# A change to a kernel

A Trainium2 kernel in Tile for eight cores. Each change is traced through the code before it is run; then its result is given, and at the end why.

## The inputs

From the reference program:

~~~python
D_MODEL = 1024
BATCH = 1
SEQ = 1024
DEPTH = 2
LRU_WIDTH = D_MODEL
LRU_BLOCKS = 8
LRU_BLOCK = LRU_WIDTH // LRU_BLOCKS
CONV_WIDTH = 4
LRU_C = 8.0
HEAD_DIM = 64
N_Q_HEADS = D_MODEL // HEAD_DIM
N_KV_HEADS = 2
GQA_GROUP = N_Q_HEADS // N_KV_HEADS
ATTN_WIDTH = N_Q_HEADS * HEAD_DIM
KV_WIDTH = N_KV_HEADS * HEAD_DIM
WINDOW = 128
REL_BUCKETS = 32
REL_MAX_DIST = 128
CHUNK = 128
GMLP_WIDTH = 2 * D_MODEL
GMLP_GROUPS = 8
GMLP_GROUP_DIM = GMLP_WIDTH // GMLP_GROUPS
EPS = 1e-6
N_EVEN = (DEPTH + 1) // 2
N_ODD = DEPTH // 2
IN_A_SPLITS = (LRU_WIDTH, LRU_WIDTH, ATTN_WIDTH, KV_WIDTH, KV_WIDTH, ATTN_WIDTH)
IN_A_WIDTH = sum(IN_A_SPLITS)
OUT_A_WIDTH = LRU_WIDTH + ATTN_WIDTH
IN_C_WIDTH = 3 * GMLP_WIDTH
kernel_name = "hybrid_rglru_swa_sink_chunked_gmlp"
~~~

The reference program's inputs, by name, type and shape, before any split over the cores:

~~~text
x: bfloat16 [1, 1024, 1024]
norm_a: bfloat16 [1, 1024]
w_in_a: bfloat16 [1, 1024, 4352]
conv_w: bfloat16 [1, 4, 1024]
conv_b: bfloat16 [1, 1024]
gate_a_w: bfloat16 [1, 8, 128, 128]
gate_a_b: bfloat16 [1, 1024]
gate_x_w: bfloat16 [1, 8, 128, 128]
gate_x_b: bfloat16 [1, 1024]
lru_lambda: bfloat16 [1, 1024]
q_norm_g: bfloat16 [1, 64]
k_norm_g: bfloat16 [1, 64]
sinks: bfloat16 [1, 16]
w_out_a: bfloat16 [1, 2048, 1024]
rel_bias: bfloat16 [32, 16]
norm_c: bfloat16 [1, 1024]
w_in_c: bfloat16 [1, 1024, 6144]
ln_v_g: bfloat16 [1, 2048]
ln_v_b: bfloat16 [1, 2048]
spatial_w: bfloat16 [1, 8, 128, 128]
spatial_b: bfloat16 [1, 8, 128]
w_out_c: bfloat16 [1, 2048, 1024]
~~~

## The kernel

This version passes the check below.

~~~python
import math
import numpy as np
import ml_dtypes
from concourse import mybir
import concourse.bass as bass
from concourse.replica_groups import get_cc_xor_peer_info
BF = mybir.dt.bfloat16
F32 = mybir.dt.float32
F16 = mybir.dt.float16
ALU = mybir.AluOpType
ACT = mybir.ActivationFunctionType
AX = mybir.AxisListType
EPS = 1e-6
GROUPS = [list(range(8))]
EIGHT = ("core_a", "core_b", "hbm")
def input_shard_spec():
    return {
        "conv_w": (None, None, EIGHT),
        "conv_b": (None, EIGHT),
        "gate_a_w": (None, EIGHT, None, None),
        "gate_a_b": (None, EIGHT),
        "gate_x_w": (None, EIGHT, None, None),
        "gate_x_b": (None, EIGHT),
        "lru_lambda": (None, EIGHT),
        "ln_v_g": (None, "hbm"),
        "ln_v_b": (None, "hbm"),
        "spatial_w": (None, "hbm", None, None),
        "spatial_b": (None, "hbm", None),
    }
def _tables():
    ident = np.eye(128, dtype=np.float32)
    anti = ident[::-1]
    causal = np.triu(np.ones((128, 128), np.float32))
    consts = np.concatenate([ident, anti, causal], 1)
    w = np.arange(384)
    dist = w - 127
    ok = (dist >= 0) & (dist < 128)
    d = np.where(ok, dist, 0)
    df = np.maximum(d, 1).astype(np.float32)
    large = 16 + (np.log(df / np.float32(16)) / np.float32(math.log(8.0)) * 16).astype(np.int32)
    bucket = np.where(d < 16, d, np.minimum(large, 31))
    hot = np.zeros((33, 384), np.float32)
    hot[bucket[ok], w[ok]] = -1.0
    hot[32, ~ok] = -1.0
    first = np.zeros((8, 1), np.float32)
    first[0] = 1e9
    return consts.astype(ml_dtypes.bfloat16), hot.astype(ml_dtypes.bfloat16), first
def kernel(tc, ins, outs):
    nc = tc.nc
    out = outs[0]
    ins = {k: v[:] for k, v in ins.items()}
    consts_np, hot_np, first_np = _tables()
    consts_d = nc.inline_tensor(consts_np, name="tab_consts")
    hot_d = nc.inline_tensor(hot_np, name="tab_hot")
    first_d = nc.inline_tensor(first_np, name="tab_first")
    V, S, T, P = nc.vector, nc.scalar, nc.tensor, nc.gpsimd
    with tc.sbuf_pool(name="per", bufs=1) as per:
        def st(shape, dt, name):
            return per.tile(shape, dt, name=name)
        stream = []
        DATA = mybir.DependencyInfo(mybir.DependencyClass.Sync, mybir.DependencyReason.DATA)
        def load(dst, src, after=None):
            i = nc.sync.dma_start(out=dst, in_=src)
            if len(stream) >= 4:
                tc.add_manual_dep(i.ins, stream[-4].ins.name, DATA, reason="throttle")
            if after is not None:
                tc.add_manual_dep(i.ins, after.ins.name, DATA, reason="behind the gather")
            stream.append(i)
        E = mybir.EngineType
        man = tc.manual_schedule(engines={E.PE, E.DVE, E.Activation, E.Pool, E.SP})
        man.__enter__()
        x_own = st([128, 1024], BF, "x_own")
        xr = ins["x"][0]
        for arm in tc.SwitchCoreId([E.SP], n=128):
            row = arm.logical % 8 * 128
            nc.sync.dma_start(out=x_own[:], in_=xr[row:row + 128, :])
        woa = [per.tile([128, 2, 1024], BF, name=f"woa{i}", tag=f"woa{i}") for i in range(8)]
        def wslot(name, i):
            return per.tile([128, 8, 512], BF, name=name, tag=f"wic{i}")
        wts = st([128, 4, 128], BF, "wts")
        brow = st([128, 4, 128], BF, "brow")
        ncg = st([128, 8], F32, "ncg")
        ident = st([128, 384], BF, "ident")
        recvL = st([128, 8, 128], BF, "recvL")
        recvA = st([128, 8, 128], BF, "recvA")
        I128 = ident[:, 0:128]
        J128 = ident[:, 128:256]
        causT = ident[:, 256:384]
        S.dma_start(out=ident[:], in_=consts_d[:])
        zero = st([128, 512], BF, "zero")
        V.memset(zero[:], 0.0)
        ready = st([128, 1], F32, "ready")
        S.activation(ready[:], zero[:, 0:1], ACT.Sqrt)
        pool_a_cm = tc.sbuf_pool(name="pa", bufs=1)
        pa = pool_a_cm.__enter__()
        ps_cm = tc.psum_pool(name="psa", bufs=1)
        ps = ps_cm.__enter__()
        def at(shape, dt, name, bufs=1, tag=None):
            return pa.tile(shape, dt, name=name, bufs=bufs, tag=tag or name)
        def bank(dt=F32):
            return ps.tile([128, 512 if dt == F32 else 1024], dt, name="s", tag="s", bufs=4)
        def wide():
            return ps.tile([128, 1024], F32, name="w", tag="w", bufs=2)
        hT = [at([128, 2, 8, 128], F16, f"hT{q}") for q in range(4)]
        kvx = at([128, 384], F16, "kvx")
        recvG = at([128, 8, 128], BF, "recvG")
        coll = tc.collective(replica_groups=GROUPS, shared_outs=[*(t[:] for t in hT), recvL[:], recvG[:], kvx[:]], sems=7, stream="a")
        cc = coll.__enter__()
        w_in = ins["w_in_a"][0].rearrange("(k p) n -> p k n", p=128)
        wkv = at([128, 8, 256], BF, "wkv")
        for q in range(2):
            load(wkv[:, q * 4:q * 4 + 4, :], w_in[:, q * 4:q * 4 + 4, 3072:3328])
        pid = nc.sync.partition_id()
        par = pid % 2
        pm = at([128, 1], F32, "pm")
        wq = [wslot("wq0", 8), wslot("wq1", 0)]
        wa = at([128, 3, 8, 128], BF, "wa")
        def load_q(n, parts, after=None):
            for q in parts:
                load(wq[n][:, 2 * q:2 * q + 2], w_in[:, 2 * q:2 * q + 2, 2048 + n * 512:2560 + n * 512], after)
        def load_a(i, off, after=None):
            load(wa[:, i], w_in[:, :, bass.ds(pid * 128 + off, 128)], after)
        load_q(0, [0, 1])
        load_a(0, 0)
        prm = at([128, 24], BF, "prm")
        nat = at([8, 128], BF, "nat")
        S.dma_start(out=nat[:], in_=ins["norm_a"][0].rearrange("(k p) -> k p", p=128))
        S.dma_start(out=prm[:, 23:24], in_=ins["lru_lambda"].rearrange("o p -> p o"))
        relb = at([33, 16], BF, "relb")
        hot = at([33, 384], BF, "hot")
        V.memset(relb[32:33, :], -1e9)
        P.dma_start(out=relb[0:32, :], in_=ins["rel_bias"])
        P.dma_start(out=hot[:], in_=hot_d[:])
        gw = at([128, 256], BF, "gw")
        gqk = at([128, 2, 64], BF, "gqk")
        P.dma_start(out=gqk[:, 0], in_=ins["q_norm_g"].broadcast_to([128, 64]))
        P.dma_start(out=gqk[:, 1], in_=ins["k_norm_g"].broadcast_to([128, 64]))
        prf = at([128, 8], F32, "prf")
        epst = st([128, 3], F32, "epst")
        V.memset(epst[:, 2:3], -0.5)
        six = st([128, 1], F32, "six")
        V.memset(six[:], 1.0 / 16)
        V.memset(epst[:, 0:1], EPS)
        V.memset(epst[:, 1:2], 64 * EPS)
        pna = bank()
        warm = wide()
        for i in range(11):
            T.matmul(warm[:, 0:512], lhsT=zero[:, 0:128], rhs=zero[:], start=True, stop=True)
            if i == 7:
                T.matmul(pna[:, 0:8], lhsT=nat[:], rhs=I128[0:8, 0:8], start=True, stop=True)
        def norm_rows(x):
            sq = at([128, 1024], BF, "sq", 1, "t2k")
            ssx = at([128, 2], F32, "ssx")
            rsx = at([128, 1], F32, "rsx")
            S.activation(sq[:, 0:512], x[:, 0:512], ACT.Square, accum_out=ssx[:, 0:1])
            V.tensor_tensor_reduce(sq[:, 512:1024], x[:, 512:1024], x[:, 512:1024], 1.0, 1024 * EPS, ALU.mult, ALU.add, ssx[:, 1:2])
            S.activation(rsx[:], ssx[:, 0:1], ACT.Sqrt, bias=ssx[:, 1:2])
            V.reciprocal(rsx[:], rsx[:])
            return rsx
        def norm_diag(rsx):
            dgx = at([128, 128], BF, "dgx")
            V.tensor_scalar(dgx[:], I128, rsx[:], None, ALU.mult)
            return dgx
        def norm_mm(x, dgx, pt, q, n):
            for k in range(n):
                kk = q * n + k
                T.matmul(pt[:, k, :], lhsT=x[:, kk * 128:(kk + 1) * 128], rhs=dgx[:], start=(k == 0), stop=(k == n - 1))
        prl = at([128, 16], F32, "prl")
        s2 = at([128, 1], F32, "s2")
        l1 = at([128, 1], F32, "l1")
        l2 = at([128, 1], F32, "l2")
        hba = at([128, 2], F32, "hba")
        gf = at([128, 64], F32, "gf")
        snkf = at([128, 16], F32, "snkf")
        dg = at([128, 4, 128], BF, "dg")
        def derive_lambda():
            V.tensor_copy(prl[:, 15:16], prm[:, 23:24])
            lam = prl[:, 15:16]
            V.tensor_scalar(l1[:], lam, -1.0, None, ALU.mult)
            V.tensor_tensor(l2[:], l1[:], lam, ALU.min)
            S.activation(l2[:], l2[:], ACT.Exp)
            S.activation(l2[:], l2[:], ACT.Ln, bias=1.0)
            S.activation(ready[:], zero[:, 0:1], ACT.Tanh)
        def derive_rates():
            V.scalar_tensor_tensor(s2[:], l1[:], 0.0, l2[:], ALU.max, ALU.add)
            V.tensor_scalar(s2[:], s2[:], -4.0, None, ALU.mult)
        def derive_conv():
            V.tensor_copy(prl[:, 8:15], prm[:, 16:23])
            V.tensor_scalar(hba[:], prl[:, 13:15], 0.5, None, ALU.mult)
            for k in range(4):
                V.tensor_scalar(dg[:, k, :], I128, prl[:, 8 + k:9 + k], None, ALU.mult)
        def derive_late():
            V.tensor_copy(prl[:, 0:8], prm[:, 8:16])
            V.tensor_scalar(snkf[:], snk[:], -1.0, None, ALU.mult)
            V.tensor_copy(ncg[:], prl[:, 0:8])
        hi_o = at([128, 8, 128], F16, "hi_o")
        vt = at([128, 2, 2, 72], F16, "vt")
        V.memset(vt[:, :, :, 64:65], 2.0)
        zaT = at([128, 3 + 1024], BF, "zaT")
        V.memset(zaT[:, 0:3], 0.0)
        rso = norm_rows(x_own)
        for i, nm in enumerate(["conv_b", "gate_a_b", "gate_x_b"]):
            S.dma_start(out=prm[:, 20 + i:21 + i], in_=ins[nm].rearrange("o p -> p o"))
        S.dma_start(out=prm[:, 16:20], in_=ins["conv_w"][0].rearrange("w p -> p w"))
        dgo = norm_diag(rso)
        V.tensor_scalar(prf[:], pna[:, 0:8], 32.0, None, ALU.mult)
        pto = [bank()[:, 0:256].rearrange("p (k t) -> p k t", k=2) for _ in range(4)]
        for q in range(4):
            norm_mm(x_own, dgo, pto[q], q, 2)
            ks = slice(2 * q, 2 * q + 2)
            last_hi = V.tensor_tensor(hi_o[:, ks, :], pto[q], prf[:, ks].unsqueeze(2).broadcast_to([128, 2, 128]), ALU.mult)
            sl = hT[q][:]
            inc = cc.remote_dma_broadcast_einops(sl, hi_o[:, ks, :], remote_sem=cc.sems[q], repeat="R p k t -> S p k R t")
            cc.wait_inc(cc.sems[q], inc, acquire=[sl])
        def queries_mm(pq, n, ks):
            for k in ks:
                T.matmul(pq, lhsT=hi_o[:, k, :], rhs=wq[n][:, k, :], start=(k == 0), stop=(k == 7))
        pf = wide()
        T.matmul(pf[0:16, 0:384], lhsT=relb[:], rhs=hot[:], start=True, stop=True)
        fb = at([16, 384], BF, "fb")
        fd = nc.dram_tensor("bias_rows", [16, 384], BF)
        i16 = at([128, 128], F16, "i16")
        V.tensor_copy(fb[:], pf[0:16, 0:384])
        V.tensor_copy(i16[:], I128)
        load_q(0, [2, 3], last_hi)
        nc.sync.dma_start(out=gw[:, 0:128], in_=ins["gate_a_w"][0, 0])
        nc.sync.dma_start(out=gw[:, 128:256], in_=ins["gate_x_w"][0, 0])
        load_a(1, 1024)
        P.dma_start(out=fd[:], in_=fb[:])
        snk = at([128, 16], BF, "snk")
        P.dma_start(out=snk[:], in_=ins["sinks"][0:1, :].broadcast_to([128, 16]))
        P.dma_start(out=prm[:, 8:16], in_=ins["norm_c"][0].rearrange("(k p) -> p k", p=128))
        wsn = at([128, 4, 128], BF, "wsn")
        nc.sync.dma_start(out=pm[:], in_=first_d[bass.ds(pid, 1), :].broadcast_to([128, 1]))
        bias = at([128, 16, 256], BF, "bias")
        fap = fd[:]
        def load_bias(q):
            load(bias[:, 4 * q:4 * q + 4], bass.AP(fap.tensor, q * 4 * 384, [[1, 128], [384, 4], [1, 256]]))
        load_bias(0)
        load_q(1, [0, 1, 2, 3])
        load_bias(1)
        load_a(2, 3328)
        load_bias(2)
        load_bias(3)
        def bias_mask(q, eng=V):
            eng.tensor_scalar(bias[:, 4 * q:4 * q + 4, 128:256], bias[:, 4 * q:4 * q + 4, 128:256], pm[:], None, ALU.add)
        w_oa = ins["w_out_a"][0].rearrange("(k p) n -> p k n", p=128)
        w_ic = ins["w_in_c"][0].rearrange("(k p) n -> p k n", p=128)
        w_oc = ins["w_out_c"][0].rearrange("(k p) n -> p k n", p=128)
        for i in range(8):
            for q in range(2):
                load(woa[i][:, q], w_oa[:, 2 * i + q])
        wic = {}
        def load_c(nm, slot, base, c):
            t = wslot(f"wc_{nm}{c}", slot)
            wic[nm, c] = t
            for q in range(4):
                load(t[:, 2 * q:2 * q + 2], w_ic[:, 2 * q:2 * q + 2, bass.ds(par * 1024 + base + c * 512, 512)])
        kT = at([128, 2, 256], F16, "kT")
        def norm_sq(src, heads):
            w = heads * 64
            sqk = at([128, 512], F32, "sqk", 1, "t2k") if heads == 8 else at([128, 128], F32, "sqk2")
            S.activation(sqk[:, 0:w], src, ACT.Square)
            return sqk
        def norm_red(sqk, heads):
            w = heads * 64
            ss = at([128, 8], F32, "ss", 2)
            V.tensor_reduce(ss[:, 0:heads], sqk[:, 0:w].rearrange("p (a b) -> p a b", a=heads), AX.X, ALU.add)
            V.tensor_scalar(ss[:, 0:heads], ss[:, 0:heads], 64 * EPS, 2.0 ** -20, ALU.add, ALU.mult)
            P.tensor_tensor(ss[:, 0:heads], ss[:, 0:heads], epst[:, 2:3].broadcast_to([128, heads]), ALU.pow)
            return ss[:, 0:heads].unsqueeze(2).broadcast_to([128, heads, 64])
        def inv_norm(src, heads):
            return norm_red(norm_sq(src, heads), heads)
        def keys_hi(hi):
            pk = bank()
            for k in range(8):
                T.matmul(pk[:, 0:256], lhsT=hi[:, k, :], rhs=wkv[:, k, :], start=(k == 0), stop=(k == 7))
            return pk
        def keys_norm(pk, slot):
            rs = inv_norm(pk[:, 0:128], 2)
            kg = at([128, 2, 64], F32, "kg")
            kvs = at([128, 384], F16, "kvs")
            kh = kvs[:, 0:256].rearrange("p (g a d) -> p g a d", g=2, a=2)
            S.copy(kvs[:, 256:384], pk[:, 128:256])
            V.tensor_tensor(kg[:], pk[:, 0:128].rearrange("p (g d) -> p g d", g=2), gf[:].unsqueeze(1).broadcast_to([128, 2, 64]), ALU.mult)
            V.tensor_tensor(kh, kg[:].unsqueeze(2).broadcast_to([128, 2, 2, 64]), rs[:, :, 0:1].unsqueeze(2).broadcast_to([128, 2, 2, 64]), ALU.mult)
            return kvs, kh
        def keys_t(khs):
            pt = bank()
            for slot, kh in enumerate(khs):
                for g in range(2):
                    T.matmul(pt[:, (g * 2 + slot) * 128:(g * 2 + slot + 1) * 128], lhsT=kh[:, g].rearrange("p a b -> p (a b)"), rhs=J128, start=True, stop=True)
            S.copy(kT[:], pt[:].rearrange("p (g t) -> p g t", g=2))
        def values_t(own, prev):
            pv = bank()
            for c, v in enumerate((own, prev)):
                T.matmul(pv[:, c * 128:(c + 1) * 128], lhsT=J128, rhs=v, start=True, stop=True)
            V.tensor_copy(vt[:, :, :, 0:64], pv[:, 0:256].rearrange("p (c g d) -> p c g d", c=2, g=2))
        qT = [at([128, 4, 128], F16, f"qT{n}") for n in range(2)]
        def queries_norm(pq, rs):
            qh = at([128, 8, 64], F16, "qh")
            V.tensor_tensor(qh[:], pq.rearrange("p (h d) -> p h d", h=8), rs, ALU.mult)
            return qh
        def queries_t(n, qh):
            pt = bank(F16)
            for h in range(4):
                T.transpose(pt[:, h * 128:(h + 1) * 128], qh[:, 2 * h:2 * h + 2].rearrange("p a b -> p (a b)"), i16[:])
            (S.copy if n else V.tensor_copy)(qT[n][:].rearrange("p h t -> p (h t)"), pt[:, 0:512])
        def scores(g):
            sc = wide()
            sv = sc[:].rearrange("p (h j) -> p h j", h=4)
            kg = g // 2
            for b in range(2):
                for h in range(2):
                    hd = 4 * g + 2 * b + h
                    half = slice(64 * h, 64 * h + 64)
                    T.matmul(sv[:, 2 * h + b, :], lhsT=qT[hd // 8][half, hd % 8 // 2, :], rhs=kT[half, kg, :], start=(b == 0), stop=(b == 1))
            return sv
        def softmax_dve(g, sv):
            mx = at([128, 4], F32, "mx", 2)
            es = at([128, 4], F32, "es", 2)
            pe = at([128, 4, 256], BF, "pe", 2)
            hs = slice(4 * g, 4 * g + 4)
            sb = at([128, 4, 256], F32, "sb0", 1, "wkv") if g % 2 == 0 else per.tile([128, 4, 256], F32, name="sb1", tag="wic7")
            for h in range(4):
                V.tensor_tensor_reduce(sb[:, h, :], sv[:, h % 2 * 2 + h // 2, :], bias[:, 4 * g + h, :], 1.0, snkf[:, 4 * g + h:4 * g + h + 1], ALU.add, ALU.min, mx[:, h:h + 1])
            return mx, es, pe, sb, hs
        def softmax_sink(t):
            mx, es, pe, sb, hs = t
            P.tensor_tensor(es[:], mx[:], snkf[:, hs], ALU.subtract)
            return t
        def softmax_exp(t, heads):
            mx, es, pe, sb, hs = t
            for h in heads:
                S.activation(pe[:, h, :], sb[:, h, :], ACT.Exp, bias=mx[:, h:h + 1], scale=-1.0)
        def softmax_end(t):
            mx, es, pe, sb, hs = t
            S.activation(es[:], es[:], ACT.Exp)
            return pe, es
        def softmax_act(t):
            softmax_exp(t, range(4))
            return softmax_end(t)
        def softmax(g, sv):
            return softmax_act(softmax_sink(softmax_dve(g, sv)))
        def probs_mm(g, pe):
            pp = bank(BF)
            for h in range(4):
                for c in range(2):
                    T.transpose(pp[:, (h * 2 + c) * 128:(h * 2 + c + 1) * 128], pe[:, h, c * 128:(c + 1) * 128], I128)
            return pp
        def probs_copy(pp, on_act):
            pT = at([128, 4, 2, 128], BF, "pT", 2)
            (S.copy if on_act else V.tensor_copy)(pT[:].rearrange("p h c q -> p (h c q)"), pp[:])
            return pT
        def probs_t(g, pe, on_act=False):
            return probs_copy(probs_mm(g, pe), on_act)
        def values(g, pT, es):
            values_out(values_mm(g, pT, es))
        def values_mm(g, pT, es):
            kg = g // 2
            po = bank()
            for h in range(4):
                for c in range(2):
                    T.matmul(po[:, h * 72:h * 72 + 65], lhsT=pT[:, h, c, :], rhs=vt[:, c, kg, 0:65], start=(c == 0), stop=(c == 1))
            pov = po[:, 0:288].rearrange("p (h d) -> p h d", h=4)
            rd = at([128, 4], F32, "rd", 2)
            return po, pov, rd, es, g
        def values_out(t):
            po, pov, rd, es, g = t
            V.scalar_tensor_tensor(rd[:], es[:], 2.0, pov[:, :, 64], ALU.mult, ALU.add)
            V.reciprocal(rd[:], rd[:])
            V.tensor_tensor(yb[:, g * 256:(g + 1) * 256].rearrange("p (h d) -> p h d", h=4), pov[:, :, 0:64], rd[:].unsqueeze(2).broadcast_to([128, 4, 64]), ALU.mult)
        xa = at([128, 1024], BF, "xa")
        sg = at([128, 1024], BF, "sg")
        ti = at([128, 1024], F32, "ti")
        aa = at([128, 1024], F32, "aa")
        a2 = at([128, 1024], F32, "a2")
        hbuf = a2
        def zmat(m, hh):
            return zpart(bank(), m, hh, range(8))
        def zpart(p, m, hh, ks):
            for k in ks:
                T.matmul(p[:], lhsT=wa[:, m, k, :], rhs=hT[k // 2][:, k % 2, hh * 4:hh * 4 + 4, :], start=(k == 0), stop=(k == 7))
            return p
        def gate_t(p):
            tg = at([128, 512], F32, "tg", 2)
            S.activation(tg[:], p[:], ACT.Tanh, scale=0.5)
            return tg
        def gate_m(p, tg, hh, dst):
            V.scalar_tensor_tensor(dst[:, hh * 512:(hh + 1) * 512], tg[:], 1.0, p[:], ALU.add, ALU.mult)
        def gate(p, hh, dst):
            gate_m(p, gate_t(p), hh, dst)
        def lru_conv(pxa, hh, ks):
            for k in ks:
                T.matmul(pxa[:], lhsT=dg[:, k, :], rhs=zaT[:, hh * 512 + k:hh * 512 + k + 512], start=(k == 0), stop=(k == 3))
        def lru_in(hh):
            pxa = bank()
            lru_conv(pxa, hh, range(4))
            lru_bias(pxa, hh)
        def lru_bias(pxa, hh):
            sl = slice(hh * 512, (hh + 1) * 512)
            if hh == 0:
                S.activation(xa[:, sl], pxa[:], ACT.Identity, bias=prl[:, 12:13])
            else:
                V.tensor_scalar(xa[:, sl], pxa[:], prl[:, 12:13], None, ALU.add)
        def lru_gates(hh):
            sl = slice(hh * 512, (hh + 1) * 512)
            pri = wide()
            pr = pri[:, 0:512]
            pi = pri[:, 512:1024]
            T.matmul(pr, lhsT=gw[:, 0:128], rhs=xa[:, sl], start=True, stop=True)
            T.matmul(pi, lhsT=gw[:, 128:256], rhs=xa[:, sl], start=True, stop=True)
            tr = aa[:, sl]
            S.activation(tr, pr, ACT.Tanh, bias=hba[:, 0:1], scale=0.5)
            S.activation(ti[:, sl], pi, ACT.Tanh, bias=hba[:, 1:2], scale=0.5)
            S.activation(tr, tr, ACT.Exp, bias=s2[:], scale=s2[:])
        def lru_input(hh):
            sl = slice(hh * 512, (hh + 1) * 512)
            V.scalar_tensor_tensor(ti[:, sl], ti[:, sl], 1.0, xa[:, sl], ALU.add, ALU.mult)
        def lru_square(hh):
            sl = slice(hh * 512, (hh + 1) * 512)
            V.tensor_tensor(a2[:, sl], aa[:, sl], aa[:, sl], ALU.mult)
        def a2a(dst, src, i):
            inc = cc.remote_dma_broadcast_einops(dst, src, remote_sem=cc.sems[i], rearrange="R p S f -> S p R f")
            cc.wait_inc(cc.sems[i], inc, acquire=[dst])
        yb = at([128, 1024], BF, "yb")
        sgb = at([128, 8, 128], BF, "sgb")
        yT = at([128, 8, 128], BF, "yT")
        yf = yT[:].rearrange("p a b -> p (a b)")
        sgbf = sgb[:].rearrange("p a b -> p (a b)")
        pk1 = keys_hi(hi_o)
        V.scalar_tensor_tensor(gf[:], gqk[:, 0], -8.0 * 2.0 ** -20, gqk[:, 1], ALU.mult, ALU.mult)
        kvs, kh1 = keys_norm(pk1, 1)
        derive_lambda()
        derive_conv()
        derive_rates()
        for arm in tc.SwitchCoreId([E.Pool], n=128):
            r = arm.logical % 8
            nxt = (r + 1) % 8
            peer = get_cc_xor_peer_info(arm.logical, r ^ nxt, node_id_4=arm.node_id_4)
            mask = 0
            for bit in [i for i in range(16) if peer.peer_dma_mask >> i & 1][:8]:
                mask |= 1 << bit
            cc.remote_dma(kvx[:], kvs[:], remote_sem=cc.sems[6], pid=peer.peer_pid, routing_id=peer.peer_routing_id, dma_engine_mask=mask)
        cc.wait_inc(cc.sems[6], 8, acquire=[kvx[:]])
        pq0 = bank()[:]
        queries_mm(pq0, 0, range(4))
        pza = wide()
        for q in range(4):
            for hh in range(2):
                for k in (2 * q, 2 * q + 1):
                    T.matmul(pza[:, hh * 512:(hh + 1) * 512], lhsT=wa[:, 0, k, :], rhs=hT[q][:, k % 2, hh * 4:hh * 4 + 4, :], start=(k == 0), stop=(k == 7))
        S.copy(zaT[:, 3:515], pza[:, 0:512])
        V.tensor_copy(zaT[:, 515:1027], pza[:, 512:1024])
        queries_mm(pq0, 0, range(4, 6))
        lru_in(0)
        queries_mm(pq0, 0, range(6, 8))
        sq0 = norm_sq(pq0, 8)
        rs0 = norm_red(sq0, 8)
        kh0 = kvx[:, 0:256].rearrange("p (g a d) -> p g a d", g=2, a=2)
        def lru_mul(hh):
            sl = slice(hh * 512, (hh + 1) * 512)
            P.tensor_tensor(ti[:, sl], a2[:, sl], ti[:, sl], ALU.mult)
        def lru_scan(hh):
            sl = slice(hh * 512, (hh + 1) * 512)
            V.tensor_tensor_scan(hbuf[:, sl], aa[:, sl], ti[:, sl], 0.0 if hh == 0 else hbuf[:, 511:512], ALU.mult, ALU.add)
        def lru_out(hh):
            sl = slice(hh * 512, (hh + 1) * 512)
            P.tensor_tensor(yf[:, sl], hbuf[:, sl], sg[:, sl], ALU.mult)
        sc = {}
        sm = {}
        pT = {}
        pxa1 = bank()
        lru_conv(pxa1, 1, range(2))
        lru_gates(0)
        lru_conv(pxa1, 1, range(2, 4))
        lru_bias(pxa1, 1)
        keys_t((kh1, kh0))
        lru_input(0)
        qh0 = queries_norm(pq0, rs0)
        bias_mask(0, P)
        pg0 = zpart(bank(), 1, 0, range(2))
        lru_gates(1)
        lru_square(0)
        P.dma_start(out=wsn[:], in_=ins["spatial_w"][0].rearrange("g t s -> t g s"))
        P.dma_start(out=brow[:].rearrange("p g t -> p (g t)"), in_=ins["spatial_b"].rearrange("o g t -> o (g t)").broadcast_to([128, 512]))
        values_t(kvs[:, 256:384], kvx[:, 256:384])
        zpart(pg0, 1, 0, range(2, 4))
        zpart(pg0, 1, 0, range(4, 6))
        queries_t(0, qh0)
        lru_square(1)
        def lru_root(hh):
            sl = slice(hh * 512, (hh + 1) * 512)
            S.activation(a2[:, sl], a2[:, sl], ACT.Sqrt, bias=six[:], scale=-1.0 / 16)
        lru_root(0)
        lru_root(1)
        S.activation(ready[:], zero[:, 0:1], ACT.Tanh)
        lru_mul(0)
        zpart(pg0, 1, 0, range(6, 8))
        pg1 = zpart(bank(), 1, 1, range(2))
        sc[0] = scores(0)
        derive_late()
        s0 = softmax_dve(0, sc[0])
        lru_input(1)
        lru_mul(1)
        sc[1] = scores(1)
        pq1 = bank()[:]
        queries_mm(pq1, 1, range(8))
        sq1_ = norm_sq(pq1, 8)
        tg0 = gate_t(pg0)
        softmax_sink(s0)
        bias_mask(1)
        zpart(pg1, 1, 1, range(2, 8))
        lru_scan(0)
        rs1 = norm_red(sq1_, 8)
        gate_m(pg0, tg0, 0, sg)
        lru_out(0)
        softmax_exp(s0, range(2))
        tg1 = gate_t(pg1)
        softmax_exp(s0, range(2, 4))
        sm[0] = softmax_end(s0)
        gate_m(pg1, tg1, 1, sg)
        lru_scan(1)
        qh1 = queries_norm(pq1, rs1)
        lru_out(1)
        a2a(recvL[:], yT[:], 4)
        pb0 = zmat(2, 0)
        tb0 = gate_t(pb0)
        bias_mask(2)
        p0 = probs_mm(0, sm[0][0])
        pT[0] = probs_copy(p0, True)
        s1 = softmax_sink(softmax_dve(1, sc[1]))
        pb1 = zpart(bank(), 2, 1, range(6))
        queries_t(1, qh1)
        zpart(pb1, 2, 1, range(6, 8))
        sc[2] = scores(2)
        bias_mask(3, P)
        v0 = values_mm(0, pT[0], sm[0][1])
        gate_m(pb0, tb0, 0, sgbf)
        tb1 = gate_t(pb1)
        sm[1] = softmax_act(s1)
        gate_m(pb1, tb1, 1, sgbf)
        s2 = softmax_sink(softmax_dve(2, sc[2]))
        a2a(recvG[:], sgb[:], 5)
        values_out(v0)
        sc[3] = scores(3)
        pacc = [bank()[:]]
        def out_a(src, ks, n):
            for k in ks:
                T.matmul(pacc[n], lhsT=src[:, k % 8, :], rhs=woa[k // 2][:, k % 2, n * 512:(n + 1) * 512], start=(k == 0), stop=(k == 15))
        pT[1] = probs_t(1, sm[1][0], True)
        out_a(recvL, range(0, 4), 0)
        s3 = softmax_dve(3, sc[3])
        sm[2] = softmax_act(s2)
        coll.__exit__(None, None, None)
        hx = [st([128, 4, 128], BF, f"hx{n}") for n in range(2)]
        rx2 = st([128, 13], F32, "rx2")
        rxr = st([128, 1], F32, "rxr")
        rx3 = st([128, 12], F32, "rx3")
        yx = [st([128, 4, 128], BF, f"yx{n}") for n in range(2)]
        gat = [st([128, 8, 256], BF, f"gat{n}") for n in range(4)]
        shared = [t[:] for t in (*hx, rx2, rxr, rx3, *yx, *gat)]
        oc_cm = tc.collective(replica_groups=GROUPS, shared_outs=shared, sems=11, stream="out")
        oc = oc_cm.__enter__()
        def swap(dst, src, sem):
            for arm in tc.SwitchCoreId([E.Pool], n=128):
                peer = get_cc_xor_peer_info(arm.logical, 1, node_id_4=arm.node_id_4)
                oc.remote_dma(dst, src, remote_sem=oc.sems[sem], pid=peer.peer_pid, routing_id=peer.peer_routing_id, dma_engine_mask=peer.peer_dma_mask)
            oc.wait_inc(oc.sems[sem], 16, acquire=[dst])
        softmax_sink(s3)
        values(1, pT[1], sm[1][1])
        sm[3] = softmax_act(s3)
        out_a(recvL, range(4, 8), 0)
        pT[2] = probs_t(2, sm[2][0])
        pacc.append(wide()[:, 0:512])
        out_a(recvL, range(0, 4), 1)
        def att_t(n):
            py = bank(BF)
            for k in range(4):
                T.transpose(py[:, k * 128:(k + 1) * 128], yb[:, (n * 4 + k) * 128:(n * 4 + k + 1) * 128], I128)
            V.tensor_tensor(recvA[:, n * 4:n * 4 + 4, :], py[:, 0:512].rearrange("p (k t) -> p k t", k=4), recvG[:, n * 4:n * 4 + 4, :], ALU.mult)
        att_t(0)
        p3 = probs_mm(3, sm[3][0])
        v2 = values_mm(2, pT[2], sm[2][1])
        pT[3] = probs_copy(p3, False)
        values_out(v2)
        out_a(recvL, range(4, 6), 1)
        pw = bank(BF)
        for g in range(4):
            T.transpose(pw[:, g * 128:(g + 1) * 128], wsn[:, g, :], I128)
        S.copy(wts[:], pw[:, 0:512].rearrange("p (g t) -> p g t", g=4))
        P.tensor_tensor(wts[:], wts[:], causT.unsqueeze(1).broadcast_to([128, 4, 128]), ALU.mult)
        values(3, pT[3], sm[3][1])
        out_a(recvA, range(8, 12), 0)
        att_t(1)
        out_a(recvL, range(6, 8), 1)
        load_c("v", 4, 2048, 0)
        load_c("v", 5, 2048, 1)
        load_c("g", 6, 4096, 0)
        load_c("u", 0, 0, 0)
        load_c("g", 8, 4096, 1)
        load_c("u", 7, 0, 1)
        pool_a_cm.__exit__(None, None, None)
        with tc.sbuf_pool(name="pc", bufs=1, reuse_waits="tile") as pc:
            def ct(shape, dt, name, bufs=1):
                return pc.tile(shape, dt, name=name, bufs=bufs)
            woc = [[ct([128, 8, 256], BF, f"woc{i}_{h}") for h in range(2)] for i in range(4)]
            lng = ct([128, 1024], BF, "lng")
            lnb = ct([128, 1024], BF, "lnb")
            P.dma_start(out=lng[:], in_=ins["ln_v_g"].broadcast_to([128, 1024]))
            P.dma_start(out=lnb[:], in_=ins["ln_v_b"].broadcast_to([128, 1024]))
            for h in range(2):
                first_k = (par if h == 0 else (pid + 1) % 2) * 8
                for i in range(4):
                    for q in range(2):
                        load(woc[i][h][:, 4 * q:4 * q + 4], w_oc[:, bass.ds(first_k + 4 * q, 4), i * 256:(i + 1) * 256])
            x1 = ct([128, 1024], F32, "x1")
            x1b = ct([128, 1024], BF, "x1b")
            sq1 = ct([128, 512], BF, "sq1")
            ss1 = ct([128, 2], F32, "ss1")
            hc = [ct([128, 4, 128], BF, f"hc{n}") for n in range(2)]
            def residual_b(n):
                sl = slice(n * 512, (n + 1) * 512)
                V.tensor_tensor(x1b[:, sl], pacc[n], x_own[:, sl], ALU.add)
                S.activation(sq1[:], x1b[:, sl], ACT.Square, accum_out=ss1[:, n:n + 1])
            def residual_f(n):
                sl = slice(n * 512, (n + 1) * 512)
                V.tensor_tensor(x1[:, sl], pacc[n], x_own[:, sl], ALU.add)
            def norm_c_t(n):
                ptx = bank(BF)
                for k in range(4):
                    T.transpose(ptx[:, k * 128:(k + 1) * 128], x1b[:, (n * 4 + k) * 128:(n * 4 + k + 1) * 128], I128)
                V.tensor_tensor(hc[n][:], ptx[:, 0:512].rearrange("p (k t) -> p k t", k=4), ncg[:, 4 * n:4 * n + 4].unsqueeze(2).broadcast_to([128, 4, 128]), ALU.mult)
                swap(hx[n][:], hc[n][:], n)
            def zmm(p, h, nm, c, ks):
                for k in ks:
                    T.matmul(p, lhsT=h[k // 4][:, k % 4, :], rhs=wic[nm, c][:, k, :], start=(k == 0), stop=(k == 7))
            out_a(recvA, range(12, 16), 0)
            residual_b(0)
            out_a(recvA, range(8, 12), 1)
            norm_c_t(0)
            out_a(recvA, range(12, 16), 1)
            residual_b(1)
            pvo = [bank(), bank()]
            for c in range(2):
                zmm(pvo[c][:], hc, "v", c, range(0, 4))
                if c == 0:
                    norm_c_t(1)
            m2 = ct([128, 13], F32, "m2")
            m3 = ct([128, 12], F32, "m3")
            rvb = ct([128, 2], F32, "rvb")
            V.tensor_tensor(m2[:, 12:13], ss1[:, 0:1], ss1[:, 1:2], ALU.add)
            V.tensor_scalar(m2[:, 12:13], m2[:, 12:13], 1.0 / 1024, EPS, ALU.mult, ALU.add)
            V.tensor_copy(rvb[:, 0:1], m2[:, 12:13])
            hr = ct([128, 2], F32, "hr")
            hrb = ct([128, 2, 2], BF, "hrb")
            rrow = ct([128, 128], F32, "rrow")
            P.tensor_tensor(hr[:, 0:1], rvb[:, 0:1], epst[:, 2:3], ALU.pow)
            swap(rxr[:], hr[:, 0:1], 10)
            residual_f(0)
            residual_f(1)
            for c in range(2):
                zmm(pvo[c][:], hc, "v", c, range(4, 8))
                V.bn_stats(m2[:, 6 * c:6 * c + 6], pvo[c][:])
            swap(rx2[:], m2[:], 2)
            V.tensor_copy(hr[:, 1:2], rxr[:])
            V.tensor_copy(hrb[:, 0], hr[:])
            V.tensor_tensor(hrb[:, 1], hr[:], hrb[:, 0], ALU.subtract)
            prow = bank()
            hcs = [ct([128, 4, 128], BF, f"hcs{n}") for n in range(2)]
            hxs = [ct([128, 4, 128], BF, f"hxs{n}") for n in range(2)]
            for r in range(2):
                for i in range(2):
                    T.matmul(prow[:, r * 128:(r + 1) * 128], lhsT=hrb[:, i, r:r + 1].broadcast_to([128, 128]), rhs=I128, start=(i == 0), stop=(i == 1))
            S.copy(rrow[:], prow[:, 0:128])
            for n in range(2):
                V.tensor_tensor(hxs[n][:], hx[n][:], prow[:, 128:256].unsqueeze(1).broadcast_to([128, 4, 128]), ALU.mult)
                P.tensor_tensor(hcs[n][:], hc[n][:], rrow[:].unsqueeze(1).broadcast_to([128, 4, 128]), ALU.mult)
            pvx = [bank(), bank()]
            for c in range(2):
                zmm(pvx[c][:], hx, "v", c, range(8))
                V.bn_stats(m3[:, 6 * c:6 * c + 6], pvx[c][:])
            swap(rx3[:], m3[:], 3)
            vn = [[ct([128, 512], BF, f"vn{r}{c}") for c in range(2)] for r in range(2)]
            def spatial_stats(r, mine, theirs):
                ag = ct([128, 24], F32, f"ag{r}")
                mv = ct([128, 2], F32, f"mv{r}")
                c1 = ct([128, 1], F32, f"c1{r}")
                c0 = ct([128, 1], F32, f"c0{r}")
                V.tensor_copy(ag[:, 0:12], mine[:, 0:12])
                V.tensor_copy(ag[:, 12:24], theirs[:, 0:12])
                V.bn_aggr(mv[:], ag[:])
                V.scalar_tensor_tensor(c1[:], rvb[:, r:r + 1], EPS, mv[:, 1:2], ALU.mult, ALU.add)
                P.tensor_tensor(c1[:], c1[:], epst[:, 2:3], ALU.pow)
                V.scalar_tensor_tensor(c0[:], mv[:, 0:1], -1.0, c1[:], ALU.mult, ALU.mult)
                return c0, c1
            def spatial_norm(r, st_, pv, engs):
                c0, c1 = st_
                for c in range(2):
                    S.activation(vn[r][c][:], pv[c][:], ACT.Identity, bias=c0[:], scale=c1[:])
                for c in range(2):
                    sl = slice(c * 512, (c + 1) * 512)
                    engs[c].tensor_tensor(vn[r][c][:], vn[r][c][:], lng[:, sl], ALU.mult)
                    engs[c].tensor_tensor(vn[r][c][:], vn[r][c][:], lnb[:, sl], ALU.add)
            V.tensor_copy(rvb[:, 1:2], rx2[:, 12:13])
            spatial_norm(1, spatial_stats(1, m3, rx2), pvx, (V, V))
            own_stats = spatial_stats(0, m2, rx3)
            yT2 = [[ct([128, 4, 128], BF, f"yT{r}{c}") for c in range(2)] for r in range(2)]
            def spatial(r, c):
                psg = bank()[:]
                for j in range(4):
                    T.matmul(psg[:, j * 128:(j + 1) * 128], lhsT=vn[r][c][:, j * 128:(j + 1) * 128], rhs=wts[:, 2 * c + j // 2, :], start=(j == 0), stop=(j == 3))
                return psg
            def gate_c(r, c, tgc, pg):
                V.scalar_tensor_tensor(tgc[:], tgc[:], 1.0, pg, ALU.add, ALU.mult)
            def gate_s(c, psg, tgc, bc):
                b4 = bc[:].rearrange("p (g a t) -> p g a t", g=2, a=2)
                V.tensor_tensor(b4, psg.rearrange("p (g a t) -> p g a t", g=2, a=2), brow[:, 2 * c:2 * c + 2].unsqueeze(2).broadcast_to([128, 2, 2, 128]), ALU.add)
                V.tensor_tensor(bc[:], bc[:], tgc[:], ALU.mult)
            def gmm(p, hs, nm, c, ks):
                for k in ks:
                    for j in range(4):
                        T.matmul(p[:, j * 128:(j + 1) * 128], lhsT=wic[nm, c][:, k, j * 128:(j + 1) * 128], rhs=hs[k // 4][:, k % 4, :], start=(k == 0 and j == 0), stop=(k == 7 and j == 3))
            def gated(r, c):
                tgc = ct([128, 512], F32, "tgc", 2)
                bc = ct([128, 512], F32, "bc", 2)
                hs = hxs if r else hcs
                if r:
                    wgu = wide()
                    pg, pu = wgu[:, 0:512], wgu[:, 512:1024]
                else:
                    pg, pu = bank()[:], wide()[:, 0:512]
                gmm(pg, hs, "g", c, range(8))
                S.activation(tgc[:], pg, ACT.Tanh, scale=0.5)
                if r:
                    gmm(pu, hs, "u", c, range(8))
                    psg = spatial(r, c)
                    gate_c(r, c, tgc, pg)
                    gate_s(c, psg, tgc, bc)
                else:
                    gate_c(r, c, tgc, pg)
                    gmm(pu, hs, "u", c, range(4))
                    psg = spatial(r, c)
                    gate_s(c, psg, tgc, bc)
                    gmm(pu, hs, "u", c, range(4, 8))
                V.scalar_tensor_tensor(yT2[r][c][:].rearrange("p k t -> p (k t)"), pu, 0.5, bc[:], ALU.mult, ALU.mult)
                if r:
                    swap(yx[c][:], yT2[r][c][:], 4 + c)
            gated(1, 0)
            spatial_norm(0, own_stats, pvo, (V, P))
            gated(1, 1)
            gated(0, 0)
            gated(0, 1)
            ob = ct([128, 1024], BF, "ob")
            ov = out[0].rearrange("(r p) n -> p r n", p=128)
            pieces = [(i * 256, i * 256 + 256) for i in range(4)]
            acc = [wide(), bank(), bank(), wide()]
            def out_c(n, ys, half, ks):
                for k in ks:
                    T.matmul(acc[n][:, 0:256], lhsT=ys[k // 4][:, k % 4, :], rhs=woc[n][half][:, k, :], start=(half == 0 and k == 0), stop=(half == 0 and k == 7))
            for n in range(2):
                out_c(n, yT2[0], 0, range(4))
                out_c(n, yx, 1, range(8))
            for n, (a, b) in enumerate(pieces):
                if n >= 2:
                    out_c(n, yT2[0], 0, range(4))
                    out_c(n, yx, 1, range(8))
                out_c(n, yT2[0], 0, range(4, 8))
                V.tensor_tensor(ob[:, a:b], acc[n][:, 0:256], x1[:, a:b], ALU.add)
            for arm in tc.SwitchCoreId([E.Pool, E.SP], n=128):
                rank = arm.logical % 8
                if rank:
                    peer = get_cc_xor_peer_info(arm.logical, rank, node_id_4=arm.node_id_4)
                    for n, (a, b) in enumerate(pieces):
                        oc.remote_dma(gat[n][:, rank, :], ob[:, a:b], remote_sem=oc.sems[6 + n], pid=peer.peer_pid, routing_id=peer.peer_routing_id, dma_engine_mask=peer.peer_dma_mask)
                else:
                    total = sum(bin(get_cc_xor_peer_info(arm.logical + r, r, node_id_4=arm.node_id_4).peer_dma_mask).count("1") for r in range(1, 8))
                    for n, (a, b) in enumerate(pieces):
                        oc.wait_inc(oc.sems[6 + n], total, acquire=[gat[n][:]])
                        nc.sync.dma_start(out=ov[:, 0, a:b], in_=ob[:, a:b])
                        nc.sync.dma_start(out=ov[:, 1:8, a:b], in_=gat[n][:, 1:8, :])
            oc_cm.__exit__(None, None, None)
        man.__exit__(None, None, None)
        ps_cm.__exit__(None, None, None)
~~~

## The check

Each version is built for the chip and then run in the instruction-level simulator with its race detector on. The run must end, and the outputs must be finite and agree with the reference within bounds. A version can fail by a data race, a semaphore race, a deadlock, NaN or inf, wrong values, a read of memory that it has not written, or a refusal by the build. The simulator fills memory that was never written with NaN and refuses most reads of bytes that still belong to an earlier tile. Tile gives a tile its slot at its first write; tiles of one tag take their slots in the order in which the code first writes them, while other ready work may be reordered; a deadlock over slots is found when the kernel is built.

## Change 1, to the kernel above

~~~diff
--- before.py
+++ after.py
@@ -663,23 +663,28 @@
                 zmm(pvo[c][:], hc, "v", c, range(4, 8))
                 V.bn_stats(m2[:, 6 * c:6 * c + 6], pvo[c][:])
             swap(rx2[:], m2[:], 2)
-            V.tensor_copy(hr[:, 1:2], rxr[:])
-            V.tensor_copy(hrb[:, 0], hr[:])
-            V.tensor_tensor(hrb[:, 1], hr[:], hrb[:, 0], ALU.subtract)
             prow = bank()
             hcs = [ct([128, 4, 128], BF, f"hcs{n}") for n in range(2)]
             hxs = [ct([128, 4, 128], BF, f"hxs{n}") for n in range(2)]
-            for r in range(2):
+            def root_row(r):
+                V.tensor_copy(hrb[:, r, 0:1], hr[:, r:r + 1])
+                V.tensor_tensor(hrb[:, r, 1:2], hr[:, r:r + 1], hrb[:, r, 0:1], ALU.subtract)
                 for i in range(2):
-                    T.matmul(prow[:, r * 128:(r + 1) * 128], lhsT=hrb[:, i, r:r + 1].broadcast_to([128, 128]), rhs=I128, start=(i == 0), stop=(i == 1))
+                    T.matmul(prow[:, r * 128:(r + 1) * 128], lhsT=hrb[:, r, i:i + 1].broadcast_to([128, 128]), rhs=I128, start=(i == 0), stop=(i == 1))
+            root_row(0)
             S.copy(rrow[:], prow[:, 0:128])
             for n in range(2):
-                V.tensor_tensor(hxs[n][:], hx[n][:], prow[:, 128:256].unsqueeze(1).broadcast_to([128, 4, 128]), ALU.mult)
                 P.tensor_tensor(hcs[n][:], hc[n][:], rrow[:].unsqueeze(1).broadcast_to([128, 4, 128]), ALU.mult)
             pvx = [bank(), bank()]
-            for c in range(2):
-                zmm(pvx[c][:], hx, "v", c, range(8))
-                V.bn_stats(m3[:, 6 * c:6 * c + 6], pvx[c][:])
+            zmm(pvx[0][:], hx, "v", 0, range(8))
+            V.bn_stats(m3[:, 0:6], pvx[0][:])
+            zmm(pvx[1][:], hx, "v", 1, range(3))
+            V.tensor_copy(hr[:, 1:2], rxr[:])
+            root_row(1)
+            for n in range(2):
+                V.tensor_tensor(hxs[n][:], hx[n][:], prow[:, 128:256].unsqueeze(1).broadcast_to([128, 4, 128]), ALU.mult)
+            zmm(pvx[1][:], hx, "v", 1, range(3, 8))
+            V.bn_stats(m3[:, 6:12], pvx[1][:])
             swap(rx3[:], m3[:], 3)
             vn = [[ct([128, 512], BF, f"vn{r}{c}") for c in range(2)] for r in range(2)]
             def spatial_stats(r, mine, theirs):
@@ -731,9 +736,10 @@
                 else:
                     pg, pu = bank()[:], wide()[:, 0:512]
                 gmm(pg, hs, "g", c, range(8))
+                if r:
+                    gmm(pu, hs, "u", c, range(8))
                 S.activation(tgc[:], pg, ACT.Tanh, scale=0.5)
                 if r:
-                    gmm(pu, hs, "u", c, range(8))
                     psg = spatial(r, c)
                     gate_c(r, c, tgc, pg)
                     gate_s(c, psg, tgc, bc)
~~~

### Trace

1. The diff, hunk by hunk.
 - Hunk 1a removes the joint `hr[:, 1:2]` copy and the two-column `hrb` build. It touches `hr` [128,2] F32, `hrb` [128,2,2] BF and `rxr`, which is written by the peer under `oc.sems[10]`.
 - Hunk 1b adds `root_row(r)`, which indexes `hrb` as [row, hi/lo] instead of [hi/lo, row]. It writes `prow` columns r*128 to r*128+128, in one PSUM bank of tag "s".
 - Hunk 1c calls `root_row(0)`, copies `rrow`, makes `hcs`, then starts `pvx[0]` and `pvx[1]` (tag "s"). The `hxr` read, `root_row(1)` and the two `hxs` products move between `zmm(pvx[1][:], hx, "v", 1, range(3))` and `range(3, 8)`.
 - Hunk 2, in `gated`, moves the `pu` matmuls for r=1 ahead of the Tanh. It touches `wgu` (tag "w").
 - Correction to 1c: the buffer read there is `rxr`; no name `hxr` exists in the code.

2. Hunk 1a/1b, the operands. For r=0, `hrb[:, 0, 0:1]` takes bf16 of `hr[:, 0:1]`, and `hrb[:, 0, 1:2]` takes the remainder. For r=1 the same happens at `hrb[:, 1, 0:1]` and `hrb[:, 1, 1:2]`. The matmul reads `hrb[:, r, i:i + 1].broadcast_to([128, 128])` for i=0 and 1, so the four columns (0,0), (0,1), (1,0), (1,1) are each written before they are read. The operands are SBUF bf16 of the same shape as before, with a changed offset only. `hr[:, 0:1]` is written by `P.tensor_tensor(hr[:, 0:1], rvb[:, 0:1], epst[:, 2:3], ALU.pow)`, and `hr[:, 1:2]` by the moved copy just before `root_row(1)`. No unwritten byte is read here.

3. Hunk 1b, accumulation bits. Does the `start` of row 1 harm row 0? Row 0 runs start at i=0 and stop at i=1, and is complete before row 1 starts. The Trainium skill's PSUM page says a first matmul clears the bits over the bank but not the data, so columns 0:128 would keep their values, and `rrow` is copied from them earlier anyway. The groups do not interleave, so this closes.

4. Hunk 1c, the wait for `rxr`. It is filled by `swap(rxr[:], hr[:, 0:1], 10)`, whose `oc.wait_inc(oc.sems[10], 16, acquire=[dst])` stands earlier and is unmoved. The read is only later than before, and the peer sends its value before its own `hx` work. No semaphore count changes.

5. Hunk 1c, the PSUM slots. `bank()` returns `ps.tile(..., name="s", tag="s", bufs=4)`, so four tiles may be live. `pacc[0]` is a tile of "s"; `pacc[1]` is a `wide()` tile and does not count. The list of live "s" tiles runs as follows.
 - At `norm_c_t(1)`: `pacc[0]`, `pvo[0]`, `pvo[1]` and its `ptx`, four in all.
 - After the `hc[1]` product `ptx` is free, and after `residual_f(0)` `pacc[0]` is free. Live: `pvo[0]`, `pvo[1]`.
 - `prow` is first written by `root_row(0)`. Live: three.
 - `pvx[0]` is first written by `zmm(pvx[0][:], hx, "v", 0, range(8))`. Live: four.
 - `pvx[1]` is first written by `zmm(pvx[1][:], hx, "v", 1, range(3))`, at k=0. This is a fifth tile.

6. Which of the four can be released before that first write? `pvo[0]` and `pvo[1]` are read last by `spatial_norm(0, own_stats, pvo, (V, P))`, which stands after `gated(1, 0)`. `pvx[0]` is read last by `spatial_norm(1, spatial_stats(1, m3, rx2), pvx, (V, V))`, after `swap(rx3[:], m3[:], 3)`, and `m3[:, 6:12]` needs `pvx[1]` complete. None of the three can come free first.

7. That leaves `prow`. Before the change, both its rows and all its reads stood ahead of `pvx`: `S.copy(rrow[:], prow[:, 0:128])` and the two `hxs` products on `prow[:, 128:256]`. So its slot came free without needing anything of `pvx[1]`, and the fifth tile could take it. That accounts for the count of five against four in the old text.

8. After the change, the last accesses of `prow` are the two matmuls of `root_row(1)` and then `V.tensor_tensor(hxs[n][:], hx[n][:], prow[:, 128:256]...)` for n=0 and 1. All are written after the three matmuls of `pvx[1]`. Can TensorE issue `root_row(1)` ahead of them? The section is opened by `tc.manual_schedule(engines={E.PE, E.DVE, E.Activation, E.Pool, E.SP})`, with PE in the set, so PE follows the written order; `man.__exit__` comes only at the end.

9. The chain is therefore: `pvx[1]` k=0 on PE waits for the slot of `prow`; `prow` is released after the `hxs` products on Vector; these wait for `root_row(1)` on PE; and that stands behind `pvx[1]` k=0 on PE. It is a cycle, independent of timing and of the core. For the loop at the tail, k=3 to 7 and `bn_stats` into `m3[:, 6:12]` are never reached. Could another tag help? The "w" tiles have their own two slots, and 4 banks of "s" plus 2×2 banks of "w" already make up all eight banks.

10. Hunk 2, for r=1, c=0 and c=1. `wgu` is 1024 F32, 4 KiB, thus two banks: `pg` in the first and `pu` in the second. The Tanh reads `pg` while the `pu` matmuls may write the other bank; both come before `spatial` and `gate_c`, and `pu` is read last by the `yT2` product. For r=0 the branch is unchanged. No new tile is made, and PE's own order is the same as before, so this hunk adds no wait.

11. Weighing. The operand changes, the `rxr` wait, the accumulation bits and the `wgu` banks are consistent. The slot cycle of steps 5 to 9 is certain on every schedule: `pvo[0]`, `pvo[1]`, `prow` and `pvx[0]` hold all four "s" slots when `pvx[1]` needs one, and `prow` can be freed only by work behind that write. A deadlock over slots is found when the kernel is built, so it precedes any fault of the run. The forecast is a deadlock.

Verdict before the run: it deadlocks (chance of passing: 3 in 100).

### Result

The version deadlocked.

~~~text
concourse.bass_interp.DeadlockException: Deadlock detected!
Tile s_1640 (needed by I-1650, InstMatmult from kernel.py::637) is waiting for a slot of tag 's' (without tag= or offset=, a tile's tag is its name) of pool 'psa' (bufs=4); all of that tag's slots are held by s_1199, s_1200, s_1627, s_1639.
If the tiles on a line above must be live at the same time, raise bufs= for their tag or give some of them another tag.
Core 0, ins I-1651, InstMatmult from kernel.py::637 deadlocked waiting for instruction I-1650, InstMatmult from kernel.py::637 to start in instruction I-1651
Core 0, ins I-1652, InstMatmult from kernel.py::637 deadlocked waiting for instruction I-1651, InstMatmult from kernel.py::637 to start in instruction I-1652
Core 0, ins I-1656, InstMatmult from kernel.py::673 deadlocked waiting for instruction I-1652, InstMatmult from kernel.py::637 to start in instruction I-1656
Core 0, ins I-1657, InstMatmult from kernel.py::673 deadlocked waiting for instruction I-1656, InstMatmult from kernel.py::673 to start in instruction I-1657
Core 0, ins I-1658, InstTensorTensor from kernel.py::685 deadlocked waiting for instruction I-1657, InstMatmult from kernel.py::673 to complete in instruction I-1658
Core 0, ins I-1659, InstTensorTensor from kernel.py::685 deadlocked waiting for instruction I-1657, InstMatmult from kernel.py::673 to complete in instruction I-1659
Core 0, ins I-1659, InstTensorTensor from kernel.py::685 deadlocked waiting for instruction I-1658, InstTensorTensor from kernel.py::685 to start in instruction I-1659
Core 0, ins I-1660, InstMatmult from kernel.py::637 deadlocked waiting for instruction I-1657, InstMatmult from kernel.py::673 to start in instruction I-1660
Core 0, ins I-1661, InstMatmult from kernel.py::637 deadlocked waiting for instruction I-1660, InstMat
~~~

## Trying a fix

Steps 5 to 9 found it. s_1640 is pvx[1], first written by I-1650; s_1199 and s_1200 are pvo, s_1627 is prow, s_1639 is pvx[0]. I-1656 and I-1657 are root_row(1), I-1658 and I-1659 the hxs products. Row 1 needs a slot outside tag "s".

~~~diff
--- before.py
+++ after.py
@@ -664,5 +664,5 @@
                 V.bn_stats(m2[:, 6 * c:6 * c + 6], pvo[c][:])
             swap(rx2[:], m2[:], 2)
-            prow = bank()
+            prow = [bank(), wide()]
             hcs = [ct([128, 4, 128], BF, f"hcs{n}") for n in range(2)]
             hxs = [ct([128, 4, 128], BF, f"hxs{n}") for n in range(2)]
@@ -671,7 +671,7 @@
                 V.tensor_tensor(hrb[:, r, 1:2], hr[:, r:r + 1], hrb[:, r, 0:1], ALU.subtract)
                 for i in range(2):
-                    T.matmul(prow[:, r * 128:(r + 1) * 128], lhsT=hrb[:, r, i:i + 1].broadcast_to([128, 128]), rhs=I128, start=(i == 0), stop=(i == 1))
+                    T.matmul(prow[r][:, 0:128], lhsT=hrb[:, r, i:i + 1].broadcast_to([128, 128]), rhs=I128, start=(i == 0), stop=(i == 1))
             root_row(0)
-            S.copy(rrow[:], prow[:, 0:128])
+            S.copy(rrow[:], prow[0][:, 0:128])
             for n in range(2):
                 P.tensor_tensor(hcs[n][:], hc[n][:], rrow[:].unsqueeze(1).broadcast_to([128, 4, 128]), ALU.mult)
@@ -683,5 +683,5 @@
             root_row(1)
             for n in range(2):
-                V.tensor_tensor(hxs[n][:], hx[n][:], prow[:, 128:256].unsqueeze(1).broadcast_to([128, 4, 128]), ALU.mult)
+                V.tensor_tensor(hxs[n][:], hx[n][:], prow[1][:, 0:128].unsqueeze(1).broadcast_to([128, 4, 128]), ALU.mult)
             zmm(pvx[1][:], hx, "v", 1, range(3, 8))
             V.bn_stats(m3[:, 6:12], pvx[1][:])
~~~

Row 0's bank is released by the rrow copy, which needs nothing of pvx[1], so that tile gets the fourth "s" slot. Row 1 takes a "w" slot: only pacc[1] can still hold the other, and residual_f(1) ends it. The two hxs products free row 1's slot before gated(1, 1) needs it. The PSUM total stays at eight banks. The remaining risk is a fault that the deadlock hid, in the moved rxr read or the reordered gate, and it looks small. Chance of passing: 92 in 100.

The patched version passed the check.

The run confirms that with row 1 outside tag "s" no deadlock remains and no hidden fault shows; the patched version was not run on a chip. The patch cures the fault and keeps the split rows and the reordered gate. It spends a free "w" slot; the later `wgu` tiles' matmuls read `hxs` anyway. Starting `pvx[1]` after `root_row(1)` and the `hxs` products would also serve, so row 1 does not have to leave tag "s". No run tested a hunk alone.

## Why change 1 failed

The rule comes from the check's description and the code: a tile gets its slot at its first write, and an engine in written order cannot reach a release that stands behind that write. Before the change, every use of `prow` stood before the first write of `pvx[0]`, so its slot came free without any work on `pvx`.

On a chip. The build stops while the instructions are being ordered, so no program exists and nothing reaches a chip.

The trace in hindsight. The forecast was right, by the right cause. Steps 5 to 9 decided it.

Step 5 is false in one count: "At `norm_c_t(1)`: `pacc[0]`, `pvo[0]`, `pvo[1]` and its `ptx`, four in all". `norm_c_t(1)` is called under `if c == 0`, before `zmm` first writes `pvo[1]`, so three are live at its transposes. The later counts of two, three, four and five hold.

Step 1 misnamed `rxr` as `hxr` and corrected it there. Step 9 asks whether another tag could help and answers only that all eight banks are taken, which suggests that none could. The patched version shows otherwise: no new slot is needed, because a slot of tag "w" is free at that point and row 1 can take it. The failing run stopped before it could test the closures of steps 2, 3, 4 and 10. The patched version passes with the lines of steps 2, 4 and 10, but its two rows lie in different tiles, so it does not test step 3's shared bank.

To carry over. When uses of a tile move behind the first write of a later tile of the same tag on an engine in written order, count that tag's live tiles at that write. If they hold every slot, check that some holder's last use can be reached without that write or anything behind it.
